# A change to a kernel

A Trainium2 kernel in raw Bass. Each change is traced through the code before it is run; then its result is given, and at the end why.

## The inputs

From the reference program:

~~~python
D_MODEL = 1024
BATCH = 1
SEQ = 256
DEPTH = 1
D_MIX = D_MODEL
GLA_HEADS = 4
GLA_DV = (D_MIX // 2) // GLA_HEADS
GLA_DK = GLA_DV // 2
GLA_LOWRANK = 16
GLA_TAU = 16.0
GLA_CHUNK = 16
ATT_HEADS = 8
ATT_HD = (D_MIX - GLA_HEADS * GLA_DV) // ATT_HEADS
DILATIONS = ((128, 1), (512, 4), (2048, 16))
ATT_BLOCK = 128
N_GROUPS = 4
EXPERTS_PER_GROUP = 8
N_EXPERTS = N_GROUPS * EXPERTS_PER_GROUP
TOP_K = 2
D_FF_EXPERT = 512
MOE_BLOCK = 128
EPS = 1e-6
GLA_QK = GLA_HEADS * GLA_DK
GLA_V = GLA_HEADS * GLA_DV
ATT_W = ATT_HEADS * ATT_HD
IN_SIZES = (GLA_QK, GLA_QK, GLA_V, GLA_V, GLA_LOWRANK, ATT_W, ATT_W, ATT_W)
IN_SPLITS = tuple(sum(IN_SIZES[:i + 1]) for i in range(len(IN_SIZES) - 1))
IN_COLS = sum(IN_SIZES)
CTX_LEN = 256
GRID_W = 64
CHUNK = 64
HG_DK = 128
HG_HEADS = D_MODEL // HG_DK
HG_DV = D_MODEL // HG_HEADS
HG_FDIM = HG_HEADS * HG_DK
HG_VDIM = HG_HEADS * HG_DV
ML_HEADS = 4
ML_DV = D_MODEL // ML_HEADS
ML_DK = ML_DV // 2
ML_QKDIM = ML_HEADS * ML_DK
def setup_inputs(seed=0):
    out = dict(first_inputs(seed))
    for name, value in second_inputs(seed + 1).items():
        if name != "x":
            out[name + "_2"] = value
    return out
def setup_inputs(seed=0):
    import zlib
    import numpy as np
    out = dict(_drawn_inputs(seed))
    spreads = {}
    factors = {'router_group_b': 6.566,
     'router_expert_b': 3.429,
     'ctx_2': 2.771,
     'b_ada_2': 2.693,
     'norm1_g_2': 8.0,
     'norm2_g_2': 11.787,
     'hg_lb_logits_2': 6.852,
     'hg_norm_g_2': 8.0,
     'ml_conv_b_2': 64.0,
     'ml_norm_g_2': 44.694,
     'b_group_2': 20.003,
     'b_router_2': 46.504,
     'final_norm_g_2': 7.995,
     'ml_conv_w_2': 6.702}
    for name, (base, spread) in spreads.items():
        noise = np.random.default_rng([zlib.crc32(name.encode()), seed]).standard_normal(out[name].shape)
        drawn = base * np.exp(spread * noise) if base else spread * noise
        out[name] = jnp.asarray(drawn.astype(out[name].dtype))
    for name, factor in factors.items():
        out[name] = (out[name] * factor).astype(out[name].dtype)
    return out
~~~

## The kernel

This version passes the check below. Parts that the changes do not touch are left out, as marked.

~~~python
from contextlib import ExitStack, contextmanager
import concourse.bass as bass
from concourse import mybir
ALU = mybir.AluOpType
ACT = mybir.ActivationFunctionType
AX_X = mybir.AxisListType.X
F32 = mybir.dt.float32
I32 = mybir.dt.int32
U8 = mybir.dt.uint8
P = 128
D = 1024
T = 256
TT = T // P
# ... lines 14 to 17 left out
GH, GDK, GDV, GLR = 4, 64, 128, 16
AH, AHD = 8, 64
HH, HDK, HDV = 8, 128, 128
MH, MDK, MDV = 4, 128, 256
# ... lines 22 to 30 left out
        self.sem, self.n = sem, 0
# ... lines 32 to 43 left out
        def sem(name):
            sems.append(nc.alloc_semaphore(tag + name))
            return sems[-1]
# ... lines 47 to 69 left out
    c.ps = stack.enter_context(nc.psum_tensor("ps", [P, 8, BANK], F32))
# ... lines 71 to 82 left out
    c.S = c.states[:, 0:2 * D].rearrange("p (d n) -> p d n", d=2)
# ... lines 84 to 91 left out
def both_ways(eng, dst, src, sem):
    nonc = dict(allow_slow_non_contiguous=True)
    eng.dma_start(dst[:, 0, :], by_col(src), **nonc).then_inc(sem, 16)
    eng.dma_start(dst[:, 1, :], src.rearrange("o (p k) -> p (o k)", k=KD), **nonc).then_inc(sem, 16)
# ... lines 96 to 116 left out
def load_one(c, sp, sems, u, which, W, e=None, third=None):
    e = bass.ds(u, 1) if e is None else e
# ... lines 119 to 123 left out
    dst = c.ring[:, slot, :] if u < 2 else third[:, which, :]
    sp.dma_start(dst.rearrange("p (o n) -> p o n", o=1), src).then_inc(sems[slot], 16)
# ... lines 126 to 130 left out
def keep_busy(c, pe, bank, n):
    for _ in range(n):
        pe.matmul(c.ps[:, bank, 0:P], c.ident[:], c.ident[:], start=True, stop=True, skip_group_check=True)
# ... lines 134 to 136 left out
def mixer1(c, t, mod):
    nc, ps, h = c.nc, c.ps, c.h
    with phase(nc, "m1_") as (st, sb, sem):
# ... lines 140 to 143 left out
        sq = sb("sq", [P, D])
        gcol = sb("gcol", [P, KD])
        stat = sb("stat", [P, 2, 16])
# ... lines 147 to 186 left out
        hjunk = (gv[:].rearrange("p t n -> p (t n)"), sq)
# ... lines 188 to 200 left out
        s_sq, s_stat, s_rstd, s_n = sem("squares"), sem("stat"), sem("rstd"), sem("normed")
# ... lines 202 to 269 left out
        def _(pool):
# ... lines 271 to 282 left out
            pool.tensor_tensor(stat[:, 1, 0:TT], stat[:, 0, 0:TT], c.neg_half[:, 0:TT], ALU.pow).then_inc(s_rstd, 1)
# ... lines 284 to 300 left out
            pool.tensor_tensor(stat[:, 1, 0:8], stat[:, 0, 0:8], c.neg_half[:, 0:8], ALU.pow).then_inc(s_orstd, 1)
# ... lines 302 to 317 left out
        def _(pe):
            pe.wait_ge(s_ident, 1)
            keep_busy(c, pe, 4, 30)
# ... lines 321 to 326 left out
            def project(j, ks=range(KD)):
# ... lines 328 to 338 left out
                else:
                    if kind == "lr":
                        pe.wait_ge(s_lrw, 96)
                    for k in ks:
                        if j == 0 and k % 2 == 0:
                            pe.wait_ge((s_nTa, s_nTd)[(k // 2) % 2], k // 4 + 1)
                        first, end = k == 0, k == KD - 1
                        if kind == "T":
                            last = pe.matmul(ps[:, bank, 0:T], w[:, k, i * P:(i + 1) * P], nT[:, k, :], start=first, stop=end)
                        elif kind == "N":
                            last = pe.matmul(ps[:, bank, :], nT[:, k, i * P:(i + 1) * P], w[:, k, :], start=first, stop=end)
# ... lines 350 to 530 left out
            keep_busy(c, pe, 7, 4)
        @block.scalar
        def _(act):
# ... lines 534 to 539 left out
            act.activation(junk, h[:, 1, :], ACT.Square, accum_out=stat[:, 0, 1:2]).then_inc(s_sq, 1)
            act.wait_ge(s_rstd, 1)
            act.activation(n[:, 1, :], h[:, 1, :], ACT.Copy, scale=stat[:, 1, 1:2]).then_inc(s_n, 1)
            act.wait_ge(s_gain, 16)
            for b in (0, 2):
                act.wait_ge(s_tr, b + 1)
                for k in (2 * b, 2 * b + 1):
                    ins = act.activation(nT[:, k, :], ps[:, b, (k % 2) * T:(k % 2 + 1) * T], ACT.Copy, scale=gcol[:, k:k + 1])
# ... lines 548 to 554 left out
            def take(j):
# ... lines 556 to 558 left out
                if kind == "T":
                    dst = (aqT, akT)[x][:, i, :] if x < 2 else (qT, kT)[i // 2][:, i % 2, :]
                    scale = GDK ** -0.5 if x == 2 and i < 2 else 1.0
                    ins = act.activation(dst, ps[:, bank, 0:T], ACT.Copy, scale=scale)
                elif kind == "N":
                    dst = {3: gr, 4: gv, 5: av}[x][:, i, :]
                    ins = act.activation(dst, ps[:, bank, :], ACT.Silu if x == 3 else ACT.Copy)
                elif kind == "lr":
                    ins = act.activation(lrT[:], ps[:, bank, 0:T], ACT.Copy)
# ... lines 568 to 570 left out
            def exps(it):
                s = (S0[:], S1)[it]
                act.wait_ge(s_sub, it + 1)
                act.activation(s, s, ACT.Exp, scale=AHD ** -0.5).then_inc(s_exp, 1)
            def level(l):
# ... lines 576 to 578 left out
                act.activation(d[:, :, 0, :], d[:, :, 0, :], ACT.Exp, scale=-1.0 / 16).then_inc(s_E, 1)
                act.activation(d[:, :, 1, :], d[:, :, 1, :], ACT.Exp, scale=1.0 / 16).then_inc(s_E, 1)
# ... lines 581 to 592 left out
            link(act.activation(az[:], az[:], ACT.Exp, scale=-1.0))
            act.activation(az[:], az[:], ACT.Ln, bias=1.0).then_inc(s_ln, 1)
            take(16)
            for g, (it, jt, half) in enumerate(PT_GROUPS):
                act.wait_ge(s_PT, g + 1)
                hs = slice(half * 4, half * 4 + 4)
                dst = PT1[:, hs, :] if jt else PT0[:, hs, it * P:(it + 1) * P]
                act.activation(dst, ps[:, g % 4, :].rearrange("p (a n) -> p a n", a=4), ACT.Copy).then_inc(s_PTe, 1)
# ... lines 601 to 604 left out
            act.activation(mpart[:], ps[:, 7, :], ACT.Copy).then_inc(s_mptk, 1)
# ... lines 606 to 614 left out
            for b in range(2):
                act.wait_ge(s_pv, b + 1)
                act.activation(catA[:, 2 * b:2 * b + 2, :].rearrange("p k n -> p (k n)"), ps[:, 4 + b, :], ACT.Copy).then_inc(s_pvtk, 1)
            act.wait_ge(s_msum, 1)
            for r in range(2):
                ins = act.activation(c.modc[:, r, :].rearrange("p (i q) -> p q i", q=4),
                                     ps[:, 6, 0:4 * KD].rearrange("p (q i r) -> p q i r", q=4, r=2)[:, :, :, r], ACT.Copy)
# ... lines 622 to 629 left out
            for tt in range(TT):
                act.wait_ge(s_ctr, tt + 1)
                act.activation(catG[:, :, tt * P:(tt + 1) * P], ps[:, 2 + tt, :].rearrange("p (k n) -> p k n", k=4), ACT.Copy).then_inc(s_cT, 1)
            act.wait_ge(s_crs, 2)
            for tt in range(TT):
                act.activation(xc[:, tt, :], xc[:, tt, :], ACT.Copy, scale=hstat[:, 1, 6 + tt:7 + tt]).then_inc(s_cxn, 1)
# ... lines 636 to 640 left out
            def take_hT(g):
# ... lines 642 to 644 left out
                act.activation(hT[:, 4 * half:4 * half + ks, tile * P:(tile + 1) * P], ps[:, g, 0:ks * P].rearrange("p (k n) -> p k n", k=ks),
                               ACT.Copy).then_inc(s_hca, 1)
# ... lines 647 to 655 left out
        def _(dve):
# ... lines 657 to 661 left out
            dve.tensor_tensor_reduce(sq[:], h[:, 0, :], h[:, 0, :], 1.0, 0.0, ALU.mult, ALU.add, stat[:, 0, 0:1]).then_inc(s_sq, 1)
            dve.wait_ge(s_sq, 2)
            dve.tensor_scalar(stat[:, 0, 0:TT], stat[:, 0, 0:TT], 1.0 / D, EPS, ALU.mult, ALU.add).then_inc(s_stat, 1)
            dve.wait_ge(s_rstd, 1)
            dve.tensor_scalar(n[:, 0, :], h[:, 0, :], stat[:, 1, 0:1], None, ALU.mult).then_inc(s_n, 1)
# ... lines 667 to 678 left out
            for tt in range(TT):
                dd = (dist, part)[tt]
                ct, mt, tmp = cnt[:, tt, :], add[:, tt, :], sq[:, 0:T]
                m4, m16 = sq[:, 512:768].bitcast(I32), sq[:, 768:1024].bitcast(I32)
# ... lines 683 to 770 left out
            for i2 in range(TT):
                dve.wait_ge(s_og, i2 + 1)
                link(dve.tensor_copy(n[:, i2, 0:512], ps[:, i2, :]))
                link(dve.tensor_tensor(sq[:, 0:512], n[:, i2, 0:512], n[:, i2, 0:512], ALU.mult))
                link(dve.tensor_reduce(stat[:, 0, i2 * 4:i2 * 4 + 4], sq[:, 0:512].rearrange("p (a n) -> p a n", a=4), AX_X, ALU.add))
            dve.tensor_scalar(stat[:, 0, 0:8], stat[:, 0, 0:8], 1.0 / GDV, EPS, ALU.mult, ALU.add).then_inc(s_ostat, 1)
            dve.wait_ge(s_orstd, 1)
            dve.wait_ge(s_gn, 16)
            for i2 in range(TT):
                o = n[:, i2, 0:512].rearrange("p (a n) -> p a n", a=4)
                link(dve.tensor_tensor(o, o, stat[:, 1, i2 * 4:i2 * 4 + 4][:, :, None].to_broadcast([P, 4, P]), ALU.mult))
# ... lines 782 to 796 left out
def context(c, t, sb, sem, nT, sq, wide):
    ps = c.ps
# ... lines 799 to 829 left out
    V = big[:].rearrange("p (t d) -> p t d", t=TT)
# ... lines 831 to 836 left out
    XW = T + 2
# ... lines 838 to 841 left out
    K = (two(sq[:, 0:512]), two(kwF[:, 2 * XW:2 * XW + 512]))
    kdT = tuple(ap.rearrange("p (x t n) -> p x t n", x=2, t=TT) for ap in (sq[:, 512:1024], kwF[:, 2 * XW + 512:2 * XW + 1024]))
    Kc = (two(sq[:, 0:512]), two(big[:, 5 * T:7 * T]))
    sg = two(sq[:, 512:1024])
# ... lines 846 to 861 left out
    def sp_half(sp, v):
        g, second = unit(v)
        a = cols[g - 2]
        sp.dma_start(half[:, second, :].rearrange("p (k n) -> p k n", k=KD // 2),
                     t["w_in_2"][0, second * 512:second * 512 + 512, a:a + 512].rearrange("(k p) n -> p k n", p=P)).then_inc(s_w[second], 16)
        if g in ROWED and not second:
            sp.dma_start(brow2, t["b_in_2"][:, a:a + 512]).then_inc(s_row, 16)
    def sp_step(sp, i):
        for v in range(2, HALVES):
            if STEP[v - 2] + 2 == i:
                g, second = unit(v - 2)
                if second:
# ... lines 874 to 888 left out
    def act_rows(act):
        act.wait_ge(s_gm, 2)
        for b in range(4):
            act.wait_ge(s_xt, b + 1)
            for k in (2 * b, 2 * b + 1):
                ins = act.activation(nT[:, k, :], ps[:, b, (k % 2) * T:(k % 2 + 1) * T], ACT.Identity,
                                     scale=mcol[:, 0, k:k + 1], bias=c.modc[:, 1, k:k + 1])
            ins.then_inc(s_n, 1)
    def act_gates(act):
# ... lines 898 to 901 left out
        act.activation(LI, ps[0:MH, 6, :].rearrange("p (d n) -> p d n", d=2), ACT.Copy).then_inc(s_rows, 1)
        act.activation(LF, ps[0:MH, 7, :].rearrange("p (d n) -> p d n", d=2), ACT.Copy).then_inc(s_rows, 1)
# ... lines 904 to 963 left out
    def pe_main(pe, i):
# ... lines 965 to 969 left out
        g, second = unit(v)
# ... lines 971 to 980 left out
        w = half[:, second, :].rearrange("p (k n) -> p k n", k=KD // 2)
        if not second:
# ... lines 983 to 986 left out
        for b in (6, 7):
            if g in ROWED:
                for k in range(KD // 2):
                    k8 = 4 * second + k
                    mm = pe.matmul(ps[:, b, :], nT[:, k8, (b - 6) * P:(b - 5) * P], w[:, k, :], start=(k8 == 0), stop=(k8 == KD - 1),
                                   skip_group_check=True)
                if not second:
                    mm = pe.matmul(ps[:, b, :], c.ones[0:1, :], brow2, start=False, stop=False, skip_group_check=True)
            else:
                for j in range(2):
                    for k in range(KD // 2):
                        k8, at = 4 * second + k, (2 * (b - 6) + j) * P
                        mm = pe.matmul(ps[:, b, j * T:(j + 1) * T], w[:, k, at:at + P], nT[:, k8, :], start=(k8 == 0 and j == 0), stop=(k8 == KD - 1),
                                       skip_group_check=True)
            if second:
                mm.then_inc(s_fill[b], 1)
        if not second:
            mm.then_inc(s_first, 1)
    def act_early(act, i, last=False):
        if i == 2:
            act.wait_ge(s_az, 1)
            c.ach(act, act.activation(az, az, ACT.Exp, scale=-1.0))
# ... lines 1009 to 1015 left out
        for what, g, r in late if last else early[i]:
            a = units[g][1]
            if what == "hf_tr":
                act.wait_ge(s_fill[6 + r], nth[what, g, r, 6 + r])
                act.activation(kdT[r].rearrange("p x t n -> p (x t n)"), ps[:, 6 + r, :], ACT.Copy).then_inc(s_take[6 + r], 1)
            elif what == "C":
                for d in range(2):
                    act.wait_ge(s_fill[6 + d], nth[what, g, r, 6 + d])
                    act.activation(c.C[:, d, 2 * a + r, :], ps[:, 6 + d, 0:VW], ACT.Copy).then_inc(s_take[6 + d], 1)
            elif what == "states":
                d, h0 = a // 2, 4 * (a % 2) + 2 * r
                act.wait_ge(s_fill[6 + r], nth[what, g, r, 6 + r])
                act.activation(c.S[:, d, h0 * P:(h0 + 2) * P], ps[:, 6 + r, 0:2 * P], ACT.Copy).then_inc(s_take[6 + r], 1)
# ... lines 1029 to 1032 left out
    def act_main(act, i):
# ... lines 1034 to 1037 left out
        g, second = unit(at_step[i])
        kind, a = units[g]
        if not second:
# ... lines 1041 to 1046 left out
        for j in range(2):
# ... lines 1048 to 1051 left out
            elif kind == "mv":
                ins = act.activation(Vm[:, :, j, 0:MDV], two(ps[:, b, :]), ACT.Copy)
            elif kind == "hv":
                ins = act.activation(V[:, j, 512 * a:512 * a + 512], ps[:, b, :], ACT.Copy)
            else:
                d, h0 = a // 2, 4 * (a % 2) + 2 * j
                for h2 in range(2):
                    src = ps[:, b, h2 * T:(h2 + 1) * T]
                    act.activation(Fb[j][:, h2, 1:T + 1], src, ACT.Sigmoid, bias=c.bias2[:, 1 + d, h0 + h2:h0 + h2 + 1])
                    ins = act.activation(K[j][:, h2, :], src, ACT.Sigmoid, scale=-1.0, bias=nbF[:, d, h0 + h2:h0 + h2 + 1])
# ... lines 1062 to 1066 left out
    def dve_step(dve, i):
# ... lines 1068 to 1113 left out
        if i in at_step and unit(at_step[i])[1] and units[unit(at_step[i])[0]][0] in ("mk", "hf"):
# ... lines 1115 to 1118 left out
            if kind == "mk":
                for j in range(2):
                    ch = 2 * a + j
                    src, dst = Xc[:, j * XW:j * XW + T + 4], Kc[g][:, j, :]
                    link(dve.tensor_scalar(dst, src[:, 0:T], cw[:, 0, ch:ch + 1], cb[:, ch:ch + 1], ALU.mult, ALU.add))
                    for w in range(1, CONV_W):
                        ins = dve.scalar_tensor_tensor(dst, src[:, w:w + T], cw[:, w, ch:ch + 1], dst, ALU.mult, ALU.add)
# ... lines 1126 to 1149 left out
def moe(c, t, w, last):
    nc, ps, h = c.nc, c.ps, c.h
    with phase(nc, w["tag"]) as (st, sb, sem):
# ... lines 1153 to 1158 left out
        if mod is not None:
            gate_m = sb("gate_m", [P, 256])
        frow = sb("final_row", [P, D])
        n = sb("n", [P, TT, D])
        third = c.three if SETS == 3 else None
        if SETS == 3:
            nT, sq = third[:, 1, 0:KD * T].rearrange("p (k n) -> p k n", k=KD), third[:, 0, 0:D]
        else:
            nT = sb("nT", [P, KD, T])
            sq = sb("sq", [P, D])
        stat = sb("stat", [P, 2, 4])
# ... lines 1170 to 1185 left out
        both = sb("both", [P, TT, NE])
# ... lines 1187 to 1214 left out
        y = sb("y", [P, 256])
        x = context(c, t, sb, sem, nT, sq, wide) if "context" in w else None
        s_router, s_frow, s_gm = sem("router_in"), sem("final_row_in"), sem("gate_in")
        s_first, s_uph, s_tot = [sem(f"first_half_in{j}") for j in range(2)], sem("half_up_done"), sem("totals_done")
        s_sq, s_stat, s_rstd, s_n = sem("squares"), sem("stat"), sem("rstd"), sem("normed")
        s_tr, s_nTa, s_nTd, s_lg, s_lgtk = sem("tr"), sem("nT_even"), sem("nT_odd"), sem("lg_done"), sem("lg_taken")
        s_gd, s_ge, s_vd, s_ve, s_iota, s_ie = (sem(x) for x in ("gdiff", "gexp", "vdiff", "vexp", "iota", "iota_experts"))
        s_hot, s_pos, s_slot, s_rows, s_rtk = (sem(x) for x in ("hot", "pos_done", "slots", "rows_done", "rows_taken"))
        s_table = sem("block_table")
        sems = w["sems"]
        s_w1, s_w3, s_w2 = sems[0:3 * SETS:3], sems[1:3 * SETS:3], sems[2:3 * SETS:3] + sems[3 * SETS:]
        s_half = [sem(f"second_half_in{j}") for j in range(4)]
        downs = [c.ring[:, 2, :], c.ring[:, 5, :]] + ([third[:, 2, :]] if SETS == 3 else []) + [c.states[:, 0:KD * FF]]
        ONCE = SETS == 2
        DOWNS = len(downs) - ONCE
        LEAD = DOWNS - SETS
        ROTATE = (0, 1, 2, 0, 1, 2) if ONCE else ()
        down_at = lambda i: ROTATE[i] if i < len(ROTATE) else i % DOWNS
        next_down = lambda i: next((j for j in range(i + 1, STATIC) if down_at(j) == down_at(i)), None)
        down_nth = lambda i: sum(down_at(j) == down_at(i) for j in range(i + 1))
        down_uses = lambda u: sum(down_at(j) == u for j in range(STATIC))
        s_up, s_gather, s_comb, s_xm, s_down = (sem(x) for x in (
            "up_done", "gather_done", "combine_done", "x_scaled", "down_done"))
        s_silu, s_xg, s_y = sem("silu_done"), sem("x_transposed"), sem("y_taken")
        s_g, s_gT, s_Gt, s_xT, s_Gw = (sem(x) for x in ("g_ready", "gT_ready", "Gt_ready", "xT_ready", "Gw_ready"))
# ... lines 1240 to 1245 stand in the diff
        def count(eng):
            eng.wait_ge(s_table, 1)
            return eng.value_load(npair_i[0:1, 0:1], min_val=1, max_val=(MAXBLK - STATIC) // 2)
        block = st.enter_context(nc.Block())
        @block.sync
        def _(sp):
            def load_down(i):
                e = bass.ds(i, 1)
                sp.dma_start(downs[down_at(i)].rearrange("p (o n) -> p o n", o=1),
                             W[2][0, e].rearrange("o (p k) f -> p o (k f)", k=KF)).then_inc(s_w2[down_at(i)], 16)
            def load_expert(i):
                u, e, done = i % SETS, bass.ds(i, 1), i - SETS + 1
                if done == 1:
                    for half in range(2):
                        sp.wait_ge((s_uph, s_up)[half], 1)
                        cs = slice(half * KD * FF // 2, (half + 1) * KD * FF // 2)
                        for which in range(2):
                            sp.dma_start(c.ring[:, which, cs].rearrange("p (o n) -> p o n", o=1),
                                         W[which][0, e].rearrange("o (p k) f -> p o (k f)", k=KD)[:, :, cs]).then_inc((s_first, sems)[half][which], 16)
                else:
                    sp.wait_ge(s_up, done)
                    load_one(c, sp, sems, u, 0, W, e, third)
                    load_one(c, sp, sems, u, 1, W, e, third)
                later = next_down(i - SETS)
                if later is not None:
# ... lines 1271 to 1274 left out
            if mod is not None:
                for m in range(4):
                    at = 5 * D + m * 256
                    sp.dma_start(gate_m[32 * m:32 * m + 32, :], row_view(mod, at, at + 256, 32)).then_inc(s_gm, 16)
            sp.dma_start(frow[:], t[w["fg"]].rearrange("(o d) -> o d", o=1).to_broadcast([P, D])).then_inc(s_frow, 16)
            for i in range(SETS, STATIC):
                load_expert(i)
                if x is not None:
                    x.sp_step(sp, i)
            def load_last(u, e, done):
                sp.wait_ge(s_up, done)
                for half in range(2):
                    cs = slice(half * KD * FF // 2, (half + 1) * KD * FF // 2)
                    for which in range(2):
                        sp.dma_start(c.ring[:, 3 * u + which, cs].rearrange("p (o n) -> p o n", o=1),
                                     W[which][0, e].rearrange("o (p k) f -> p o (k f)", k=KD)[:, :, cs]).then_inc((sems[3 * u + which], s_half[2 * u + which])[half], 16)
                sp.wait_ge(s_down, done)
                load_one(c, sp, sems, u, 2, W, e)
            pairs = count(sp)
            er = sp.alloc_register(w["tag"] + "expert")
            def expert_of(i):
                sp.load(er, eid_i[0:1, bass.ds(i, 1)])
                return bass.ds(sp.snap(er), 1)
            with sp.Fori(0, pairs) as q:
                for u in range(2):
# ... lines 1300 to 1309 stand in the diff
                    m2_load(c, sp, t, p)
                sp.wait_ge(s_down, 2 * pairs + STATIC)
                m2_load(c, sp, t, 2)
        @block.gpsimd
        def _(pool):
            link = lambda ins: c.pch(pool, ins)
            pool.iota(ie[:], [[1, NE]], base=0, channel_multiplier=0, allow_small_or_imprecise_dtypes=True).then_inc(s_ie, 1)
            link(pool.iota(ibx[:], [[1, MAXBLK - NE]], base=0, channel_multiplier=0, allow_small_or_imprecise_dtypes=True))
            link(pool.iota(ip_i[:], [[0, 1]], base=0, channel_multiplier=1))
            link(pool.memset(tri[:], 1.0))
            pool.affine_select(out=tri[:], in_=tri[:], compare_op=ALU.is_gt, fill=0.0, base=0,
                               pattern=[[1, P]], channel_multiplier=-1).then_inc(s_iota, 1)
            if x is not None:
                x.pool_start(pool)
# ... lines 1324 to 1329 stand in the diff
            link(pool.tensor_scalar(c.rowb[:, 0:TT], stat[:, 0, 0:TT], 1.0 / D, EPS, ALU.mult, ALU.add))
            link(pool.tensor_scalar(stat[:, 1, 2:4], c.rowb[:, 0:TT], EPS, None, ALU.mult))
            pool.wait_ge(s_out, 2)
            link(pool.tensor_scalar(stat[:, 0, 2:4], stat[:, 0, 2:4], 1.0 / D, None, ALU.mult))
            link(pool.tensor_tensor(stat[:, 1, 2:4], stat[:, 1, 2:4], stat[:, 0, 2:4], ALU.add))
            link(pool.tensor_tensor(c.hsq[:], stat[:, 1, 2:4], c.neg_half[:, 0:TT], ALU.pow))
        @block.tensor
        def _(pe):
            def residual():
                for m in range(4):
                    mm = pe.matmul(ps[:, m, :].rearrange("p (t n) -> p t n", t=TT), c.ident[:], h[:, :, m * 256:(m + 1) * 256],
                              start=True, stop=False, skip_group_check=True)
                mm.then_inc(s_comb, 1)
            if x is not None:
                x.pe_transposes(pe)
                keep_busy(c, pe, 7, 14)
            else:
                residual()
            pe.wait_ge(s_hot, 1)
            pe.wait_ge(s_iota, 1)
            pe.matmul(ps[:, 4, 0:2 * NE], tri[:], both[:].rearrange("p t e -> p (t e)"), start=True, stop=False, skip_group_check=True)
            pe.matmul(ps[:, 4, NE:2 * NE], c.ones[:], both[:, 0, :], start=False, stop=True, skip_group_check=True).then_inc(s_pos, 1)
            pe.matmul(ps[:, 6, 0:NE], c.ones[:], both[:, 0, :], start=True, stop=False, skip_group_check=True)
            pe.matmul(ps[:, 6, 0:NE], c.ones[:], both[:, 1, :], start=False, stop=True, skip_group_check=True).then_inc(s_tot, 1)
            def gather():
# ... lines 1355 to 1359 left out
            def combine():
                for tt in range(TT):
                    for m in range(4):
                        r = slice(32 * m, 32 * m + 32)
                        mm = pe.matmul(ps[:, m, tt * 256:(tt + 1) * 256], GwT[r, tt * P:(tt + 1) * P], y[r, :],
                                       start=False, stop=False, skip_group_check=True)
                mm.then_inc(s_comb, 1)
            pe.wait_ge(s_n, 2)
            pe.wait_ge(s_Gt, 1)
            gather()
            keep_busy(c, pe, 7, 4 if x is not None else 8)
            def expert(i, q, u):
                here = c.ring[:, 3 * u:3 * u + 3, :] if u < 2 else third[:]
                w13 = here[:, 0:2, :].rearrange("p w (k f) -> p w k f", k=KD)
                known = isinstance(i, int)
                down = down_at(i) if known else u
                w2 = downs[down].rearrange("p (k f) -> p k f", k=KF)
                pe.wait_ge(s_xT, i + 1)
                pe.wait_ge(s_g, i + 1)
                for k in range(KD):
                    if known and k == 0:
                        pe.wait_ge(s_w1[u], 16 * q + 16)
                        pe.wait_ge(s_w3[u], 16 * q + 16)
                        if i == SETS:
                            pe.wait_ge(s_first[0], 16)
                            pe.wait_ge(s_first[1], 16)
                    elif not known and k % 4 == 0:
                        if k == 0:
# ... lines 1388 to 1393 stand in the diff
                        mm = pe.matmul(ps[32 * j:32 * j + 32, 4, 0:256].rearrange("p (w f) -> p w f", w=2),
                                       xT[:, k, :], w13[:, :, k, j * P:(j + 1) * P],
                                       start=(k == 0), stop=(k == KD - 1))
                    if known and i == 0 and k == KD // 2 - 1:
                        mm.then_inc(s_uph, 1)
                mm.then_inc(s_up, 1)
                first, second = known and i == 0, known and i == 1
                if first:
                    if x is not None:
                        x.pe_taken(pe)
                        residual()
                elif x is not None and known:
                    x.pe_early(pe, i)
# ... lines 1407 to 1416 stand in the diff
                pe.wait_ge(s_w2[down], 16 * down_nth(i) if known else 16 * q + (16 * down_uses(u) + 16))
                for j in range(KF):
                    for m in range(4):
                        mm = pe.matmul(ps[32 * m:32 * m + 32, 5, 0:256], gT[:, j, :],
                                       w2[:, j, m * 256:(m + 1) * 256], start=(j == 0), stop=(j == KF - 1))
                mm.then_inc(s_down, 1)
                if first:
                    pe.wait_ge(s_slot, 1)
                    for v in range(8):
                        mm = pe.transpose(ps[:, 6 + v // 4, (v % 4) * P:(v % 4 + 1) * P], wide[:, v, :], c.ident[:])
                    mm.then_inc(s_rows, 1)
                if x is not None and second:
                    pe.wait_ge(s_rtk, 2)
                    x.pe_gates(pe)
                    x.pe_moves(pe)
                    x.pe_main(pe, i)
            for i in range(STATIC):
                expert(i, i // SETS, i % SETS)
            pairs = count(pe)
            with pe.Fori(0, pairs) as q:
                for u in range(2):
                    expert(2 * q + (STATIC + u), q, u)
            pe.wait_ge(s_Gw, 2 * pairs + (STATIC + 1))
            pe.wait_ge(s_y, 2 * pairs + (STATIC + 1))
            combine()
            if not last:
                keep_busy(c, pe, 5, 26)
        @block.scalar
        def _(act):
            for tt in range(TT):
                act.activation(n[:, tt, :], h[:, tt, :], ACT.Copy, scale=c.hsq[:, tt:tt + 1]).then_inc(s_n, 1)
            act.wait_ge(s_gd, 1)
            act.activation(gtmp[:], gtmp[:], ACT.Exp).then_inc(s_ge, 1)
            if x is not None:
# ... lines 1451 to 1453 left out
            gated = ACT.Silu if x is None else ACT.Sigmoid
            act.activation(act_g[:], c.ones[:], gated).then_inc(s_y, 1)
            def expert(i):
                known = isinstance(i, int)
                act.wait_ge(s_up, i + 1)
                act.wait_ge(s_g, i + 1)
                act.wait_ge(s_y, i + 1)
                act.activation(act_g[:], ps[:, 4, 0:P], gated).then_inc(s_silu, 1)
                if x is not None and known:
                    x.act_early(act, i)
                def take_y():
                    act.wait_ge(s_down, i + 1)
                    act.wait_ge(s_comb, i + 1)
                    act.activation(y[:], ps[:, 5, 0:256], ACT.Copy).then_inc(s_y, 1)
                second = known and i == 1
                if x is not None and second:
                    take_y()
                    x.act_gates(act)
                if x is not None and known:
                    x.act_main(act, i)
                if mod is None and not second:
                    take_y()
            for i in range(STATIC):
                expert(i)
            pairs = count(act)
            with act.Fori(0, pairs) as q:
                for u in range(2):
                    expert(2 * q + (STATIC + u))
            act.wait_ge(s_comb, 2 * pairs + (STATIC + 1))
# ... lines 1483 to 1488 stand in the diff
                        act.wait_ge(s_end, 2)
                    for tt in range(TT):
                        at = 4 * tt + 2 * x2
                        act.activation(nT[:, at:at + 2, :], acc(tt, 2 - 2 * x2, 4 - 2 * x2), ACT.Square,
                                       accum_out=part[:, tt, x2:x2 + 1]).then_inc(s_sum, 1)
                act.wait_ge(s_end, 4)
                act.activation(n[:, 1, :], h[:, 1, :], ACT.Square, accum_out=stat[:, 0, 3:4]).then_inc(s_out, 1)
        @block.vector
        def _(dve):
            link = lambda ins: c.vch(dve, ins)
            by_k = lambda v: v[:, 1, :, None].to_broadcast([P, KD, SLOTS])
            def take_x(j):
                dve.wait_ge(s_gather, j + 1)
                dve.transpose(xg[:], ps[:, 5, 0:256].rearrange("p (s k) -> p k s", k=KD)).then_inc(s_xg, 1)
                dve.wait_ge(s_xg, j + 1)
                if mod is None:
                    dve.tensor_tensor(xT[:], xg[:], by_k(gain), ALU.mult).then_inc(s_xT, 1)
                else:
                    dve.tensor_tensor(xT[:], xg[:], by_k(gain), ALU.mult).then_inc(s_xm, 1)
                    dve.wait_ge(s_xm, j + 1)
                    dve.tensor_tensor(xT[:], xT[:], by_k(shift), ALU.add).then_inc(s_xT, 1)
            dve.wait_ge(c.s_lg, ready)
            dve.wait_ge(c.s_small, SMALL)
            dve.wait_ge(c.s_gain, w["gains"])
            two = lambda v: v.rearrange("p (x e) -> p x e", x=2)
# ... lines 1514 to 1580 left out
            dve.memset(Gw2[:], 0.0).then_inc(s_Gw, 1)
# ... lines 1582 to 1588 left out
            def rows():
                dve.wait_ge(s_rows, 1)
                if x is not None:
# ... lines 1592 to 1604 left out
            def expert(i):
# ... lines 1606 to 1609 left out
                if x is not None:
# ... lines 1611 to 1631 left out
                dve.tensor_tensor(GwT[:], GwT[:], Gw2[:], ALU.add).then_inc(s_Gw, 1)
                dve.wait_ge(s_Gt, i + 3)
                step(VO - 1, dve.tensor_scalar(slot[:], slot[:], -float(SLOTS), None, ALU.add))
                dve.wait_ge(s_Gw, i + 2)
                step(VO, dve.tensor_scalar(sp_[:], sp_[:], float(SLOTS), None, ALU.add))
                if x is not None and isinstance(i, int):
# ... lines 1638 to 1640 left out
                if mod is not None:
                    dve.wait_ge(s_down, i + 1)
                    dve.tensor_tensor(y[:], ps[:, 5, 0:256], gate_m[:], ALU.mult).then_inc(s_y, 1)
            if mod is not None:
                dve.wait_ge(s_gm, 64)
            for i in range(STATIC):
                expert(i)
            pairs = count(dve)
            with dve.Fori(0, pairs) as q:
                for u in range(2):
                    expert(2 * q + (STATIC + u))
            dve.wait_ge(s_comb, 2 * pairs + (STATIC + 1))
            by_m = lambda ap: ap.rearrange("p (m n) -> p m n", m=4)
            if not last:
                dve.wait_ge(s_frow, 16)
                for m in range(4):
                    cs = slice(m * 256, m * 256 + 256)
                    if m == 2:
                        dve.wait_ge(s_sum, 2)
                    dve.tensor_tensor(h[:, :, cs], ps[:, m, :].rearrange("p (t n) -> p t n", t=TT),
                                      frow[:, None, cs].to_broadcast([P, TT, 256]), ALU.mult).then_inc(s_end, 1)
                dve.wait_ge(s_end, 4)
                dve.tensor_tensor_reduce(sq[:], h[:, 0, :], h[:, 0, :], 1.0, 0.0, ALU.mult, ALU.add, stat[:, 0, 2:3]).then_inc(s_out, 1)
                return
            for tt in range(TT):
                hv = sq[:, 512 * tt:512 * tt + 256]
                link(dve.tensor_copy(hv, ps[:, 3, tt * 256:(tt + 1) * 256]))
                dve.tensor_tensor_reduce(sq[:, 512 * tt + 256:512 * tt + 512], hv, hv, 1.0, 0.0, ALU.mult, ALU.add, part[:, tt, 1:2]).then_inc(s_sum, 1)
            dve.wait_ge(s_sum, 4)
            link(dve.tensor_reduce(stat[:, 0, 0:TT], part[:], AX_X, ALU.add))
# ... lines 1671 to 1679 stand in the diff
M2_PIECES = [("w_in_2", a) for a in (O_HQ, O_HQ + 512, O_HF, O_HF + 512, O_HF + 1024, O_HF + 1536, O_HV, O_HV + 512, O_HG, O_HG + 512,
                                     O_MQ, O_MQ + 512, O_MV, O_MV + 512, O_MG, O_MG + 512, O_P11, O_P12, O_P11 + 512, O_P12 + 512)] + \
            [(w, a) for w in ("w_branch_a_2", "w_branch_b_2", "w_out_2") for a in (0, 512)] + \
            [("w_ada_2", a) for a in (3 * D, 3 * D + 512, 4 * D, 4 * D + 512, 2 * D, 2 * D + 512, 5 * D, 5 * D + 512)]
ADA2 = 26
M2_SLOTS = ((0, ADA2, ADA2 + 2, ADA2 + 3, ADA2 + 4, ADA2 + 5, ADA2 + 6, ADA2 + 7, 24), (1, ADA2 + 1, 6, 9, 12, 15, 18, 21, 25),
            (2, 4, 7, 10, 13, 16, 19, 22), (3, 5, 8, 11, 14, 17, 20, 23))
M2_AT = {p: 4 * turn + slot for slot, ps in enumerate(M2_SLOTS) for turn, p in enumerate(ps)}
M2_BEFORE = {p: ps[turn] for ps in M2_SLOTS for turn, p in enumerate(ps[1:])}
M2_ISSUE = (ADA2, ADA2 + 1, ADA2 + 2, 4, ADA2 + 3, 5, 6, 7, ADA2 + 4, 8, 9, 10, 11, 12, 13, 14, 15, 16, 17, 18, 19, ADA2 + 5, 20, ADA2 + 6, 21, 22, ADA2 + 7,
            23, 24, 25)
def mixer2(c, t, mod):
    nc, ps, h = c.nc, c.ps, c.h
    with phase(nc, "m2_") as (st, sb, sem):
        NLV = len(LEVELS) + 1
        VW = MDV + 1
        SC = MDK ** -0.5
        ROWS = T // GRID_W
        PADW = T + CONV_W - 1
        S, C, mctx, lb, oml = c.S, c.C, c.mctx, c.lb, c.oml
        by_k = lambda v: v.rearrange("p (k n) -> p k n", k=KD)
        nT, nTp = by_k(c.three[:, 2, 0:KD * T]), by_k(c.three[:, 2, KD * T:])
        yaT, Vb = by_k(c.three[:, 1, 0:KD * T]), c.three[:, 1, KD * T:]
        Qb = c.three[:, 0, :]
        qT = yaT
# ... lines 1705 to 1717 left out
        V = Vb.rearrange("p (t d) -> p t d", t=TT)
# ... lines 1719 to 1722 left out
        X = FT[:, 0:8 * PADW].rearrange("p (a n) -> p a n", a=8)
        QK = FT[:, 2080:4128].rearrange("p (a n) -> p a n", a=8)
# ... lines 1725 to 1753 left out
        stat = sb("stat", [P, 2, 16])
# ... lines 1755 to 1774 left out
        s_ys, s_yr, s_silu, s_y, s_ytr, s_ya = (sem(a) for a in ("y_stat", "y_rstd", "hg_gate", "y_ready", "y_tr", "yaT"))
# ... lines 1776 to 1786 left out
        s_fl, s_flt, s_sg, s_B, s_yt, s_out = (sem("mg_" + a) for a in ("filler", "filler_taken", "sigmoids", "B", "yT", "out"))
# ... lines 1788 to 1822 left out
        def _(sp):
# ... lines 1824 to 1836 left out
            sp.wait_ge(s_out, 2)
            load_one(c, sp, c.s_e2, 0, 0, W)
            load_one(c, sp, c.s_e2, 2, 1, W, third=c.three)
            sp.wait_ge(s_out, 4)
            load_one(c, sp, c.s_e2, 0, 1, W)
        @block.gpsimd
        def _(pool):
# ... lines 1844 to 1880 left out
            pool.tensor_tensor(stat[:, 1, :], stat[:, 0, :], c.neg_half[:], ALU.pow).then_inc(s_yr, 1)
            pool.wait_ge(s_y, 2)
# ... lines 1883 to 1917 left out
            pool.tensor_tensor(stat[:, 1, 0:TT], stat[:, 0, 0:4:2], stat[:, 0, 1:4:2], ALU.add).then_inc(s_hrs, 1)
            pool.wait_ge(s_hrs, 1)
            pool.tensor_scalar(stat[:, 1, 0:TT], stat[:, 1, 0:TT], 1.0 / D, EPS, ALU.mult, ALU.add).then_inc(s_hrs, 1)
            pool.wait_ge(s_hrs, 2)
            pool.tensor_tensor(c.hsq[:], stat[:, 1, 0:TT], c.neg_half[:, 0:TT], ALU.pow).then_inc(s_hrs, 1)
            pool.wait_ge(s_hrs, 3)
        @block.tensor
        def _(pe):
# ... lines 1926 to 2052 left out
            pe.wait_ge(s_y, 2)
# ... lines 2054 to 2147 left out
            for half in range(2):
                w = arrived(pe, 24 + half)
                for tile in range(TT):
# ... lines 2151 to 2153 left out
                    mm.then_inc(s_out, 1)
# ... lines 2155 to 2186 left out
            keep_busy(c, pe, 7, 8)
        @block.scalar
        def _(act):
            act.activation(n[:, 1, :], h[:, 1, :], ACT.Copy, scale=c.hsq[:, 1:2]).then_inc(s_n1, 1)
            act.wait_ge(s_gm, 2)
            for b in (0, 2):
                act.wait_ge(s_tr, b + 1)
                for k in (2 * b, 2 * b + 1):
                    act.activation(nT[:, k, :], ps[:, b, (k % 2) * T:(k % 2 + 1) * T], ACT.Identity,
                                   scale=mcol[:, 0, k:k + 1], bias=c.modc[:, 0, k:k + 1]).then_inc(s_nTa, 1)
            act.wait_ge(s_n, 1)
            act.wait_ge(s_r1, 1)
            for tt in range(TT):
                act.activation(h[:, tt, :], h[:, tt, :], ACT.Copy, scale=c.rowb[:, tt:tt + 1]).then_inc(s_hsc, 1)
# ... lines 2201 to 2203 left out
            def take_ada(b, bank):
                act.wait_ge(s_as, b + 1)
                act.activation(ada_rows, ps[:, bank, :], ACT.Copy).then_inc(s_atk, 1)
                act.wait_ge(s_atk, b + 1)
            def first_keys(j):
                d, a = divmod(j, HH)
                act.wait_ge(s_f, 2 * j + 2)
                act.activation(K1[:, a, d::2], K[:, d, a, d::2], ACT.Copy).then_inc(s_km, 1)
# ... lines 2212 to 2214 left out
            for j in range(2 * HH):
# ... lines 2216 to 2219 left out
                act.activation(K[:, d, a, :], z, ACT.Sigmoid, scale=-1.0, bias=nbT[:, 1 + d, a:a + 1]).then_inc(s_ptk, 1)
# ... lines 2221 to 2227 left out
            for l in range(2, NLV):
                for hg in range(2):
# ... lines 2230 to 2232 left out
                    for d in range(2):
                        ins = act.activation(halves(Km[:, hs, :])[:, :, d, :], halves(K[:, d, hs, :])[:, :, d, :], ACT.Copy)
# ... lines 2235 to 2247 left out
            act.activation(LI, ps[0:MH, 0, :].rearrange("p (d n) -> p d n", d=2), ACT.Copy).then_inc(s_rows, 1)
            act.activation(LF, ps[0:MH, 4, :].rearrange("p (d n) -> p d n", d=2), ACT.Copy).then_inc(s_rows, 1)
# ... lines 2250 to 2252 left out
            c.ach(act, act.activation(az, az, ACT.Exp, scale=-1.0))
# ... lines 2254 to 2257 left out
            for d in range(2):
                act.activation(az[:, d, :], MM[:, d, :], ACT.Exp, scale=-1.0, bias=mctx[:, d, :]).then_inc(s_ex, 1)
            act.activation(LF, LF, ACT.Exp).then_inc(s_ex, 1)
            for b in range(4):
                act.wait_ge(s_ytr, b + 1)
                act.activation(yaT[:, 2 * b:2 * b + 2, :].rearrange("p k n -> p (k n)"), ps[:, 4 + b, :], ACT.Copy).then_inc(s_ya, 1)
            act.wait_ge(s_cv, 8)
            act.activation(QK, QK, ACT.Silu).then_inc(s_qk, 1)
            def exps(m):
                d, a = munits[m]
                act.wait_ge(s_mx, m + 1)
                for jt in range(TT):
                    act.activation(Et[:, m % 2, jt, :], Et[:, m % 2, jt, :], ACT.Exp, scale=-1.0, bias=cols[:, 0, jt, d, a:a + 1]).then_inc(s_E, 1)
            def take_filler(f):
# ... lines 2272 to 2277 left out
                else:
                    ins = act.activation(A[:, 4 * (i - 4) + j, :], src, ACT.Copy)
                ins.then_inc(s_flt, 1)
            exps(0)
            for m, (d, a) in enumerate(munits):
                for tile in range(TT):
# ... lines 2284 to 2287 left out
                    act.activation(r[:, e % 2, :], ps[:, 5 + 2 * (e % 2), 0:VW], ACT.Copy, scale=cols[:, 1, tile, d, a:a + 1]).then_inc(s_r, 1)
# ... lines 2289 to 2298 left out
            for b in (0, 2):
                act.wait_ge(s_ymt, b + 1)
                for x in range(2):
                    act.activation(ybT[:, 2 * b + x, :].rearrange("p (r q) -> p q r", r=ROWS),
                                   ps[:, 4 + b, x * T:(x + 1) * T].rearrange("p (q r) -> p q r", r=ROWS), ACT.Copy).then_inc(s_yb, 1)
# ... lines 2304 to 2308 left out
            def squares(g):
                half, tile = divmod(g, 2)
                at = 2 * tile + half
                act.activation(junk[:, g * 512:g * 512 + 512], h[:, tile, half * 512:half * 512 + 512], ACT.Square,
                               accum_out=stat[:, 0, at:at + 1]).then_inc(s_hsq, 1)
# ... lines 2314 to 2316 left out
            for g in range(3):
                half, tile = divmod(g, 2)
                act.wait_ge(s_hT, g + 1)
                act.activation(hT[:, 4 * half:4 * half + 4, tile * P:(tile + 1) * P], ps[:, g, :].rearrange("p (k n) -> p k n", k=4),
                               ACT.Copy).then_inc(s_hca, 1)
# ... lines 2322 to 2324 left out
        def _(dve):
# ... lines 2326 to 2366 left out
            def first(d):
# ... lines 2368 to 2371 left out
            def scale(l):
# ... lines 2373 to 2388 left out
            def tokens(j):
# ... lines 2390 to 2394 left out
                dst = V[:, tile, cs] if j < 4 else gate_in[:, tile, cs]
                dve.tensor_tensor(dst, ps[:, 6 + j % 2, :], bv[:, q % 2, :], ALU.add).then_inc(s_ttk, 1)
# ... lines 2397 to 2432 left out
            first(0)
# ... lines 2434 to 2438 left out
            first(1)
            gather_A(0)
            scale(2)
# ... lines 2442 to 2448 left out
            for l in range(3, NLV + 1):
                scale(l)
# ... lines 2451 to 2458 left out
            def conv(j):
                dve.wait_ge(s_xtk, j + 1)
                src, dst = X[:, j], QK[:, j, :]
                link(dve.tensor_scalar(dst, src[:, 0:T], cw[:, 0, j:j + 1], cb[:, j:j + 1], ALU.mult, ALU.add))
                for w in range(1, CONV_W):
                    ins = dve.scalar_tensor_tensor(dst, src[:, w:w + T], cw[:, w, j:j + 1], dst, ALU.mult, ALU.add)
# ... lines 2465 to 2487 left out
            for hg in range(2):
                for tile in range(TT):
# ... lines 2490 to 2493 left out
                    link(dve.tensor_reduce(stat[:, 0, tile * 8 + hg * 4:tile * 8 + hg * 4 + 4],
                                           sqs.rearrange("p (a n) -> p a n", a=4), AX_X, ALU.add))
            dve.tensor_scalar(stat[:, 0, :], stat[:, 0, :], 1.0 / HDV, EPS, ALU.mult, ALU.add).then_inc(s_ys, 1)
# ... lines 2497 to 2502 left out
            for tile in range(TT):
                yv = y[:, tile, :].rearrange("p (a n) -> p a n", a=HH)
                link(dve.tensor_tensor(yv, yv, stat[:, 1, tile * 8:tile * 8 + 8][:, :, None].to_broadcast([P, HH, HDV]), ALU.mult))
                dve.tensor_tensor(y[:, tile, :], y[:, tile, :], gate[:, tile, :], ALU.mult).then_inc(s_y, 1)
            for a in range(MH):
                link(dve.tensor_copy(sel[:, a, :], c.ident[0:MH, a:a + 1].to_broadcast([MH, P])))
            def values(j):
# ... lines 2510 to 2513 left out
                if j < 4:
                    dst = Vm[:, tile, 2 * q:2 * q + 2, 0:MDV]
                    dve.tensor_tensor(dst, ps[:, j % 4, :].rearrange("p (a n) -> p a n", a=2),
                                      bv[:, q % 2, :].rearrange("p (a n) -> p a n", a=2), ALU.add).then_inc(s_vtk, 1)
                else:
                    dst = gate_m[:, tile, (q - 2) * 512:(q - 2) * 512 + 512]
                    dve.tensor_tensor(dst, ps[:, j % 4, :], bv[:, q % 2, :], ALU.add).then_inc(s_vtk, 1)
# ... lines 2521 to 2545 left out
            for m, (d, a) in enumerate(munits):
# ... lines 2547 to 2562 left out
                for tile in range(TT):
# ... lines 2564 to 2569 left out
                    dst = y_m[:, tile, a * MDV:(a + 1) * MDV]
                    if d == 0:
                        ins = dve.tensor_scalar(dst, hh[:, 0:MDV], den[:, 0:1], None, ALU.mult)
                    else:
                        ins = dve.scalar_tensor_tensor(dst, hh[:, 0:MDV], den[:, 0:1], dst, ALU.mult, ALU.add)
                    ins.then_inc(s_cmb, 1)
                    dve.wait_ge(s_cmb, q + 1)
                    if d == 1:
                        link(dve.tensor_tensor_reduce(hh[:, 0:MDV], dst, dst, 1.0, 0.0, ALU.mult, ALU.add,
# ... lines 2579 to 2612 left out
            for half in range(2):
                cs = slice(half * 512, half * 512 + 512)
                for tile in range(TT):
                    dve.wait_ge(s_out, 2 * half + tile + 1)
# ... lines 2617 to 2671 left out
~~~

## The check

Each version is built for the chip and then run in the instruction-level simulator with its race detector on. The run must end, and the outputs must be finite and agree with the reference within bounds. A version can fail by a data race, a semaphore race, a deadlock, NaN or inf, wrong values, a read of memory that it has not written, or a refusal by the build. The simulator fills memory that was never written with NaN and refuses most reads of bytes that still belong to an earlier tile.

## Change 1, to the kernel above

~~~diff
--- before.py
+++ after.py
@@ -1240,6 +1240,7 @@
         s_vo = sem("vector_order")
         s_sum, s_end = sem("end_squares"), sem("end_rows")
         s_out = sem("out_done")
+        s_scaled, s_row0 = sem("half_scaled"), sem("half_row_ready")
         VO = 5 if x is None else 6
         W = [t[w[x]] for x in ("w1", "w3", "w2")]
         acc = lambda tt, a, b: ps[:, a:b, tt * 256:(tt + 1) * 256]
@@ -1300,10 +1301,11 @@
                     load_last(u, expert_of(2 * q + (STATIC + u)), 2 * q + (STATIC + u - 1))
             if last:
                 o = t["out"].rearrange("b (t p) d -> p (b t) d", p=P)
-                for tt in range(TT):
-                    sp.wait_ge(s_end, tt + 1)
-                    sp.dma_start(o[:, tt, :], n[:, tt, :]).then_inc(s_out, 16)
-                sp.wait_ge(s_out, 16 * TT)
+                sp.wait_ge(s_end, 1)
+                sp.dma_start(o[:, 0, :], n[:, 0, :]).then_inc(s_out, 16)
+                sp.wait_ge(s_end, 2)
+                sp.dma_start(o[:, 1, 512:D], n[:, 1, 512:D]).then_inc(s_out, 16)
+                sp.wait_ge(s_out, 16 * 3)
             else:
                 sp.wait_ge(s_up, 2 * pairs + STATIC)
                 for p in (0, 1, 3):
@@ -1324,6 +1326,9 @@
             if last:
                 pool.wait_ge(s_stat, 1)
                 pool.tensor_tensor(stat[:, 1, 0:TT], stat[:, 0, 0:TT], c.neg_half[:, 0:TT], ALU.pow).then_inc(s_rstd, 1)
+                pool.wait_ge(s_frow, 16)
+                pool.wait_ge(s_scaled, 1)
+                pool.tensor_tensor(n[:, 1, 0:512], sq[:, 0:512], frow[:, 0:512], ALU.mult).then_inc(s_row0, 1)
                 return
             pool.wait_ge(s_sum, 4)
             link(pool.tensor_tensor(stat[:, 0, 0:TT], part[:, :, 0], part[:, :, 1], ALU.add))
@@ -1388,6 +1393,10 @@
                             pe.wait_ge(s_w1[u], 16 * q + (16 * TURNS + 16))
                             pe.wait_ge(s_w3[u], 16 * q + (16 * TURNS + 16))
                         else:
+                            pe.wait_ge(s_y, i + 1)
+                            pe.wait_ge(s_Gw, i + 1)
+                            combine()
+                            keep_busy(c, pe, 7, 5)
                             pe.wait_ge(s_half[2 * u], 16 * q + 16)
                             pe.wait_ge(s_half[2 * u + 1], 16 * q + 16)
                     for j in range(4):
@@ -1407,10 +1416,10 @@
                 pe.wait_ge(s_Gt, i + 2)
                 pe.wait_ge(s_y, i + 1)
                 gather()
-                if not first:
+                if known and not first:
                     pe.wait_ge(s_Gw, i + 1)
                     combine()
-                    if x is not None and known and not second:
+                    if x is not None and not second:
                         x.pe_main(pe, i)
                 pe.wait_ge(s_gT, i + 1)
                 pe.wait_ge(s_xg, i + 2)
@@ -1483,6 +1492,10 @@
             if last:
                 for tt in range(TT):
                     act.activation(nT[:, 4 * tt:4 * tt + 3, :], acc(tt, 0, 3), ACT.Square, accum_out=part[:, tt, 0:1]).then_inc(s_sum, 1)
+                act.wait_ge(s_rstd, 1)
+                act.activation(sq[:, 0:512].rearrange("p (m n) -> p m n", m=2), acc(1, 0, 2), ACT.Copy, scale=stat[:, 1, 1:2]).then_inc(s_scaled, 1)
+                act.wait_ge(s_row0, 1)
+                act.dma_start(t["out"].rearrange("b (t p) d -> p (b t) d", p=P)[:, 1, 0:512], n[:, 1, 0:512]).then_inc(s_out, 16)
             else:
                 for x2 in range(2):
                     if x2:
@@ -1671,9 +1684,12 @@
             dve.tensor_scalar(stat[:, 0, 0:TT], stat[:, 0, 0:TT], 1.0 / D, EPS, ALU.mult, ALU.add).then_inc(s_stat, 1)
             dve.wait_ge(s_rstd, 1)
             dve.wait_ge(s_frow, 16)
-            for tt in range(TT):
-                dst = n[:, tt, :]
-                dve.scalar_tensor_tensor(by_m(dst), acc(tt, 0, 4), stat[:, 1, tt:tt + 1], by_m(frow[:]), ALU.mult, ALU.mult).then_inc(s_end, 1)
+            def row_half(tt, m):
+                return dve.scalar_tensor_tensor(by_m(n[:, tt, :])[:, m:m + 2], acc(tt, m, m + 2), stat[:, 1, tt:tt + 1], by_m(frow[:])[:, m:m + 2], ALU.mult, ALU.mult)
+            row_half(0, 2)
+            dve.wait_ge(s_scaled, 1)
+            row_half(0, 0).then_inc(s_end, 1)
+            row_half(1, 2).then_inc(s_end, 1)
 def m2_load(c, sp, t, p):
     name, a = M2_PIECES[p]
     load_cols(c, sp, c.s_m2, M2_AT[p] % 4, t[name], a)
~~~

### Trace

1. The hunks in order.
 - `s_scaled`, `s_row0`: two new semaphores in each `moe`.
 - SP tail (last only): row tile 0 stored whole at `s_end` 1, row tile 1 columns 512:1024 at `s_end` 2, then `s_out` waited to 48.
 - Pool tail: a product of `sq[:, 0:512]` and `frow[:, 0:512]` into `n[:, 1, 0:512]`, incrementing `s_row0`.
 - PE, dynamic experts, k == 4: waits on `s_y` and `s_Gw`, `combine()` on banks 0-3, five matmuls on bank 7.
 - PE after gather: `combine()` kept only for known experts.
 - ACT tail: scaled copy of banks 0-1, columns 256:512, into `sq[:, 0:512]`, then a DMA to `out`.
 - DVE tail: two full rows become three half-row operations with one new wait.

2. Is `s_comb` still counted right? `residual()` gives 1. Known experts 1 to STATIC-1 add one each. Each dynamic expert adds one, because k == 4 occurs once in k = 0..7. The final `combine()` adds one. With N = 2*pairs + STATIC the sum is 1 + (N-1) + 1 = N+1, the value of `s_comb, 2 * pairs + (STATIC + 1)`.

3. Does the earlier combine see the right y? At dynamic expert i it waits `s_y` >= i+1. ACT's initial `act_g` activation gives 1 and the y of expert i-1 gives i+1. For i = STATIC that is STATIC+1, reached by expert STATIC-1. The y of expert i cannot arrive early, since it needs `s_down` i+1, which comes after this point in PE order. This closes for both the ACT and the DVE producer of y.

4. Does it see the right GwT? `memset(Gw2)` gives 1, and the add in DVE expert(i) gives i+2, confirmed by `dve.wait_ge(s_Gw, i + 2)`. So i+1 is the add of expert i-1. The wait guarding the next overwrite of GwT is in left-out lines. The combine itself still supplies the same `s_comb` count, only earlier, after its own reads.

5. Can the earlier waits close a cycle? PE at k == 4 of expert i holds back `s_up` i+1 and the gather of i+1. It needs y(i-1), which on the ACT path asks for `s_down` i and `s_comb` i. `s_down` i comes from PE expert i-1, and `s_comb` is i after that expert's combine (1 + (i-1)). With i = STATIC: 1 + STATIC - 1 = STATIC, met. On the DVE path y(i-1) is the end of DVE expert i-1, whose printed waits concern only `s_down` i and earlier products. The wait `s_Gt, i + 3` in DVE expert(i-1) is for i+2. PE formerly waited for that value in expert i before its gather, and nothing printed makes it depend on `s_up` i+1. No cycle appears in the printed lines. The producer of `s_Gt` is left out.

6. Could a waiter have used `s_comb` as proof that the gather had finished, an order that is now reversed? The printed users are `take_y`, which needs only the y reads finished, and the tails. `take_x` waits `s_gather`, and the down matmuls wait `s_xg` i+2 before reusing bank 5. At the tail the last combine still follows every gather. Left-out DVE lines 1611 to 1631 might hold another user; that is unseen.

7. Does the combine disturb the half-finished up groups? Those accumulate in bank 4 in all four quadrants. Combine writes banks 0-3 with `start=False`, and `keep_busy` writes bank 7 with `start=True`. The Trainium skill's PSUM page says a start clears bits only within its own 2 KiB bank on the written quadrants, so the partial sums in bank 4 and in banks 0-3 survive. Within combine, row tile m writes only bank m, so two row tiles never share a bank.

8. Does bank 7 still have a reader at the first dynamic expert? In the second `moe`, `x` is None, and the row transposes in banks 6-7 are long taken. In the first, the context uses bank 7 up to step STATIC-1. The printed ACT takes (`hf_tr`, `C`, `states`, `act_main`) precede `take_y()` of expert STATIC-1 on ACT when `mod is None`. The new `pe.wait_ge(s_y, i + 1)` therefore orders them before the keep-busy matmuls. A DVE read of bank 7 in left-out lines of `dve_step` might not be covered by it. The printed part of `dve_step` reads `Xc`, which is not PSUM. This remains a small open risk.

9. The tail's `sq`. DVE writes `sq` with copies of bank 3 and their squares, and reads it in `tensor_tensor_reduce`. ACT overwrites columns 0:512 only after `s_rstd`. That follows `s_stat`, which follows DVE's `s_sum` 4 and so the completion of both DVE reductions. WAR and WAW close. Pool reads after `s_scaled`, and nobody writes `sq` afterwards.

10. Are operands legal? `acc(1, 0, 2)` is [P, 2, 256], matching the `sq` view; ACT reads PSUM and takes a [P,1] scale. Pool touches only `n`, `sq`, `frow`, all SBUF, each [P, 512]. In `row_half`, all three tensors are [P, 2, 256], with only one from PSUM.

11. PSUM collisions in the tail? ACT reads banks 0-1 while DVE's `row_half(0, 2)` reads banks 2-3. `row_half(0, 0)` touches banks 0-1 only after `dve.wait_ge(s_scaled, 1)`. The last `row_half(1, 2)` uses banks 2-3, where ACT's earlier squares finished before `s_rstd`. PE writes nothing after the final combine when `last`. Closed.

12. Coverage of n: DVE writes tile 0 columns 512:1024, tile 0 columns 0:512, and tile 1 columns 512:1024. Pool writes tile 1 columns 0:512. That is every column once. Old readers of `n` are the gathers on PE, before the last combine; Pool inherits this through ACT's `s_comb` wait and `s_scaled`.

13. `row_half(0, 2)` carries no increment. Does `s_end` 1 cover it? The increment sits on `row_half(0, 0)`, a later instruction of the same engine. The skill's PSUM page describes a strict FIFO and an increment that fires at its own instruction's completion, and its VectorE page has the next operation start only after the pipe drains. SP reading all of `n[:, 0, :]` is covered. Neither operation reads the other's output.

14. DMA semaphores. SP issues two and ACT one, each +16 on `s_out`; the sum is 48 and the only wait in this branch is 48. No subset can meet it, so the skill's warning about DMAs sharing a semaphore for partial counts does not bite. ACT issues after `s_row0`, so the Pool write is complete. ACT is an HWDGE issuer. The three DRAM regions are disjoint, and SP holds the block open for ACT's DMA.

15. Numbers: `sq` = x * rstd, then times `frow`; the old form is the same product in fp32. Tile 1 uses `stat[:, 1, 1:2]`, correct. Tail waits form a chain: squares, `s_stat`, `s_rstd`, `s_scaled`, `s_row0`/`s_end`, `s_out`, without a loop. Two extra semaphores are few, though the total cannot be formed.

16. Weighing: no printed line yields a fault. The riskiest new access is the keep-busy write on bank 7 in the first `moe`, closed for ACT readers by `pe.wait_ge(s_y, i + 1)`. Next is the reuse of `sq`, closed by `act.wait_ge(s_rstd, 1)`. The remaining doubt lies in left-out DVE lines. The forecast is a pass.

Verdict before the run: it passes the check (chance of passing: 82 in 100).

### Result

The version passed the check. It also gave the right result on a Trainium2 chip.

## Why change 1 passed

A near version failed with a data race:

~~~text
PsumBankConflict: PSUM bank conflict (core 0): DVE READ(ps) and the earlier Activation READ(ps) both use PSUM bank 0, partitions 0-31, and nothing orders them: the earlier instruction is Activation instruction #466 and engine DVE is only synchronized with Activation instructions through #465.
Prior Instruction I-11852 : ACT Activation wait:S[e2_rstd]>=1 out=[dt.float32@expert_set_2_set:[[12288, 128], [1, 512]]] in=[dt.float32@ps_set+256:[[4096, 128], [512, 2], [1, 256]], 0, dt.float32@e2_stat_set+5:[[8, 128], [1, 1]], 0] func=ActivationFunctionType.Copy  update:S[e2_half_scaled]++1
[cut]
~~~

From that version to this one:

~~~diff
--- before.py
+++ after.py
@@ -1685,6 +1685,10 @@
             dve.wait_ge(s_rstd, 1)
             dve.wait_ge(s_frow, 16)
-            dve.scalar_tensor_tensor(by_m(n[:, 0, :]), acc(0, 0, 4), stat[:, 1, 0:1], by_m(frow[:]), ALU.mult, ALU.mult).then_inc(s_end, 1)
-            dve.scalar_tensor_tensor(by_m(n[:, 1, :])[:, 2:4], acc(1, 2, 4), stat[:, 1, 1:2], by_m(frow[:])[:, 2:4], ALU.mult, ALU.mult).then_inc(s_end, 1)
+            def row_half(tt, m):
+                return dve.scalar_tensor_tensor(by_m(n[:, tt, :])[:, m:m + 2], acc(tt, m, m + 2), stat[:, 1, tt:tt + 1], by_m(frow[:])[:, m:m + 2], ALU.mult, ALU.mult)
+            row_half(0, 2)
+            dve.wait_ge(s_scaled, 1)
+            row_half(0, 0).then_inc(s_end, 1)
+            row_half(1, 2).then_inc(s_end, 1)
 def m2_load(c, sp, t, p):
     name, a = M2_PIECES[p]
~~~

The tail of the last `moe` could most easily have broken on PSUM banks 0 and 1. ACT's new scaled copy reads `acc(1, 0, 2)`, both of those banks, after `s_rstd`. DVE starts its row work after the same semaphore, so nothing else separates the two engines. In the near version DVE's first operation read `acc(0, 0, 4)`, banks 0 to 3. The message names ACT's copy (out in the expert set, `update:S[e2_half_scaled]++1`) and a DVE read, both on bank 0, partitions 0-31. DVE was synchronized only through Activation instruction #465, while the copy is #466.

This version begins with `row_half(0, 2)`, banks 2 and 3, which may overlap the copy. It then places `dve.wait_ge(s_scaled, 1)` before `row_half(0, 0)`, the only DVE operation after `s_rstd` that touches banks 0 and 1.

The rule comes from both the message and the PSUM page: two engines may not access one bank and quadrant unordered, even when both only read and the columns differ. Tile 0 and tile 1 occupy different columns of each bank, which gives no protection. By that page, where the two reads overlap in time, the chip raises `PSUM_COLLISION` and mostly returns wrong data to the readers. The near version on a chip: not run.

The trace in hindsight. The forecast was right. Step 11 decided it: ACT on banks 0-1, DVE on 2-3, then `s_scaled` before `row_half(0, 0)`. Step 16 nevertheless ranked other accesses as riskiest. Recounts agree: `s_comb` N+1, `s_out` 48, `s_y` STATIC+1 at the first dynamic expert. Step 9 holds: `hv` is written by the copy and read by `tensor_tensor_reduce`, as printed. Step 12 is unsupported in "Old readers of `n` are the gathers on PE": the gather's operands are left out, so that reader rested on a guess. Step 13 overstates the VectorE page: the page says that an operation that is not held starts earlier, and that the drain is not a data-visibility fence. The pass supports its conclusion that `s_end` 1 covers both halves. Steps 4, 5, 6 and 8 rested partly on left-out lines; the simulator pass settles these for the checker, and the chip's result was right.

To carry over. When a tail operation over several PSUM banks is split between ScalarE and VectorE, list the banks of each access, those before a common wait too, and require an order, such as a semaphore, for every shared bank and quadrant, even when both sides only read and their columns differ.
